# A change to a kernel

A Trainium2 kernel in Tile. Each change is traced through the code before it is run; then its result is given, and at the end why.

## The inputs

From the reference program:

~~~python
D_MODEL = 1024
BATCH = 1
SEQ = 2048
DEPTH = 1
HEAD_DIM = 64
ATT_WIDTH = D_MODEL // 2
N_ATT_HEADS = ATT_WIDTH // HEAD_DIM
DIL_PATTERNS = ((128, 1), (512, 4), (2048, 16))
POOL_WIDTH = D_MODEL - ATT_WIDTH
POOL_WINDOWS = (2, 4, 8, 16)
N_POOL_GROUPS = len(POOL_WINDOWS)
POOL_GROUP_DIM = POOL_WIDTH // N_POOL_GROUPS
IN_WIDTH = 3 * ATT_WIDTH + POOL_WIDTH
MIX_WIDTH = ATT_WIDTH + POOL_WIDTH
D_FF = ((8 * D_MODEL // 3 + 127) // 128) * 128
CONV_WIDTH = 3
PLE_DIM = 256
EPS = 1e-6
kernel_name = "hybrid_dilated_attn_multiscale_pool_block"
_drawn_inputs = setup_inputs
def setup_inputs(seed: int = 0) -> dict:
    key = jax.random.key(seed)
    ks = jax.random.split(key, 20)
    f32 = jnp.float32
    def nrm(k, shape, scale):
        return jax.random.normal(k, shape, f32) * scale
    return {
        "x": nrm(ks[0], (BATCH, SEQ, D_MODEL), 1.0),
        "p": nrm(ks[1], (DEPTH, BATCH, SEQ, PLE_DIM), 1.0),
        "ln_mix": 1.0 + nrm(ks[2], (DEPTH, D_MODEL), 0.02),
        "w_in": nrm(ks[3], (DEPTH, D_MODEL, IN_WIDTH), D_MODEL ** -0.5),
        "pool_w": nrm(ks[4], (DEPTH, N_POOL_GROUPS, POOL_GROUP_DIM, POOL_GROUP_DIM), POOL_GROUP_DIM ** -0.5),
        "pool_scale": 1.0 + nrm(ks[5], (DEPTH, POOL_WIDTH), 0.1),
        "w_out": nrm(ks[6], (DEPTH, MIX_WIDTH, D_MODEL), MIX_WIDTH ** -0.5),
        "ln_ffn": 1.0 + nrm(ks[7], (DEPTH, D_MODEL), 0.02),
        "w_up": nrm(ks[8], (DEPTH, D_MODEL, 2 * D_FF), D_MODEL ** -0.5),
        "conv_w": nrm(ks[9], (DEPTH, CONV_WIDTH, 2 * D_FF), CONV_WIDTH ** -0.5),
        "conv_b": nrm(ks[10], (DEPTH, 2 * D_FF), 0.02),
        "w_down": nrm(ks[11], (DEPTH, D_FF, D_MODEL), D_FF ** -0.5),
        "ln_ple": 1.0 + nrm(ks[12], (DEPTH, D_MODEL), 0.02),
        "w_ple_gate": nrm(ks[13], (DEPTH, D_MODEL, D_MODEL), D_MODEL ** -0.5),
        "w_ple": nrm(ks[14], (DEPTH, PLE_DIM, D_MODEL), PLE_DIM ** -0.5),
        "ln_final": 1.0 + nrm(ks[15], (D_MODEL,), 0.02),
    }
def setup_inputs(seed=0):
    import zlib
    import numpy as np
    out = dict(_drawn_inputs(seed))
    spreads = {}
    factors = {'ln_mix': 4.524, 'ln_ffn': 4.694, 'conv_b': 4.798, 'ln_ple': 8.0, 'ln_final': 2.861}
    for name, (base, spread) in spreads.items():
        noise = np.random.default_rng([zlib.crc32(name.encode()), seed]).standard_normal(out[name].shape)
        drawn = base * np.exp(spread * noise) if base else spread * noise
        out[name] = __import__('jax').numpy.asarray(drawn.astype(out[name].dtype))
    for name, factor in factors.items():
        out[name] = (out[name] * factor).astype(out[name].dtype)
    return out
~~~

## The kernel

This version passes the check below. Parts that the changes do not touch are left out, as marked.

~~~python
import math
from contextlib import ExitStack
import concourse.bass as bass
import concourse.tile as tile
from concourse import mybir
from concourse.masks import make_identity
from concourse._compat import with_exitstack
F32 = mybir.dt.float32
F32R = mybir.dt.float32r
AF = mybir.ActivationFunctionType
ALU = mybir.AluOpType
PSUM = bass.MemoryType.PSUM
DRAM = bass.MemoryType.DRAM
P = 128
D = 1024
KD = D // P
S = 2048
H = 8
DH = 64
NPAIR = H // 2
FF = 2816
NF = FF // P
CH = 512
NCH = S // CH
NQ = S // P
PLE = 256
KP = PLE // P
EPS = 1e-6
BIG = 3.0e38
QSCALE = -(DH ** -0.5)
WINDOWS = (2, 4, 8, 16)
V_MIX, V_FFN, V_PLE, V_FIN = 0, 8, 16, 24
V_PS = 32
V_CW = 36
V_CB = V_CW + 3 * 2 * NF
V_N = V_CB + 2 * NF
CFG = {"tt": 2, "ee": 2, 'ord': [['B', 0], ['M', 0], ['N', 0], ['S', 1], ['o', 7], ['F', 0], ['h', 2], ['nm', 0], ['fm', 0], ['l', 2], ['T', 1], ['V', 6], ['W', 6], ['ne', 0], ['fe', 0]], 'perm': [3, 2, 1, 0], 'fp': [[0], [1], [2], [3]], 'np': [[0, -1], [1], [2], [3]], 'm': [9, 10, 13, 4, 6, 7]}
class Shared:
    pass
def fp(ap):
    return ap.bitcast(F32)
def rdma(nc, dst, src):
    nc.sync.dma_start(fp(dst) if dst.dtype == F32R else dst, fp(src) if src.dtype == F32R else src)
class Ticker:
    def __init__(self):
        self.todo = []
    def later(self, n, fn):
        self.todo.append([n, fn])
    def tick(self):
        due = []
        for e in self.todo:
            e[0] -= 1
            if e[0] <= 0:
                due.append(e)
        for e in due:
            self.todo.remove(e)
            e[1]()
    def flush(self):
        while self.todo:
            self.tick()
def split(nc, hi, lo, src, low=None):
    nc.scalar.copy(hi, src)
    (low or nc.gpsimd).tensor_tensor(lo, src, fp(hi), op=ALU.subtract)
def mm3(nc, ps, wh, wl, ah, al, first, last):
    nc.tensor.matmul(ps, wh, ah, start=first, stop=False)
    nc.tensor.matmul(ps, wh, al, start=False, stop=False)
    nc.tensor.matmul(ps, wl, ah, start=False, stop=last)
def rms_scale(nc, g, st, acc, n=CH):
    nj = n // P
    accs = acc if isinstance(acc, list) else [acc]
    for j in range(nj):
        for i, a in enumerate(accs):
            nc.tensor.matmul(
                st[:, j : j + 1], a[:, j * P : (j + 1) * P], g.ones, start=i == 0, stop=i == len(accs) - 1
            )
    return inv_root(nc, g, st, nj)
def inv_root(nc, g, st, nj):
    ms = g.tiny.tile([P, 4], F32, tag="ms", bufs=2, name="ms")
    nc.scalar.activation(ms[:, :nj], st[:, :nj], AF.Identity, bias=g.eps, scale=1.0 / D)
    pw = g.tiny.tile([P, 4], F32, tag="pw", bufs=8, name="pw")
    nc.gpsimd.tensor_tensor(pw[:, :nj], ms[:, :nj], g.mhalf[:, :nj], op=ALU.pow)
    return pw
def spread_prep(nc, g, pool, pw, n=CH):
    nj = n // P
    ph = g.tiny.tile([P, 4], F32R, tag="ph", bufs=2, name="ph")
    pl = g.tiny.tile([P, 4], F32, tag="pl", bufs=2, name="pl")
# ... lines 87 to 89 left out
    for part in (fp(ph), pl):
# ... lines 91 to 99 left out
def spread(nc, pool, g, bc, dgs, n=CH):
    nj = n // P
    for i, dg in enumerate(dgs):
        nc.tensor.matmul(bc[:, :n], g.onesr, dg[:, :nj].rearrange("p a b -> p (a b)"), start=i == 0, stop=i == 1)
    if pool is None:
        return bc
    inv = pool.tile([P, CH], F32, tag="inv", bufs=1, name="inv")
    nc.scalar.copy(inv[:, :n], bc[:, :n])
    return inv
def add_square(nc, pool, acc, src, first, nsq=1, tile=None, eng=None):
    n = src.shape[-1]
    if first:
        nc.scalar.activation(acc[:, :n], src, AF.Square)
    else:
        sq = fp(tile("sq")) if tile else pool.tile([P, CH], F32, tag="sq", bufs=nsq, name="sq")
        if eng:
            eng.tensor_tensor(sq[:, :n], src, src, op=ALU.mult)
        else:
            nc.scalar.activation(sq[:, :n], src, AF.Square)
        nc.vector.tensor_tensor(acc[:, :n], acc[:, :n], sq[:, :n], op=ALU.add)
def normed(nc, g, hi, lo, src, inv, col, eng=None):
    gain = g.vec[:, col : col + 1]
    (eng or nc.vector).tensor_tensor(src, src, inv, op=ALU.mult)
    nc.scalar.activation(hi, src, AF.Copy, scale=gain)
    nc.vector.scalar_tensor_tensor(lo, src, gain, fp(hi), op0=ALU.mult, op1=ALU.subtract)
ACFG = dict(nk=3, sc=5, ml=[[1,3,5,11],[1,3,5,7]], pq=[], ph=[1,2,4,8], fi=1, mn=[1,2],ld=4, lu=2, la=3, a0=1, low=[[[1, 0], [1, 1], [1, 1], [0, 0]], [[0, 0]] * 4, [[0, 0]] * 4], man=("PE", "ACT", "DVE", "POOL"))
EN = dict(PE=mybir.EngineType.PE, ACT=mybir.EngineType.Activation, DVE=mybir.EngineType.DVE, POOL=mybir.EngineType.Pool)
def phase_project(tc, g, xT, w_in, pool_w, rcnt):
    nc = tc.nc
    tk = g.ticker
    NZ, NV = 6, 3
    chunks = [(0, 256), (256, 256)] + [(t, CH) for t in range(CH, S, CH)]
    with ExitStack() as ctx:
        wres = ctx.enter_context(tc.tile_pool(name="a_w", bufs=1, reuse_waits="tile"))
        sb = ctx.enter_context(tc.tile_pool(name="a_sb", bufs=1, reuse_waits="tile"))
        psum = ctx.enter_context(tc.tile_pool(name="a_ps", bufs=6, space=PSUM, reuse_waits="tile"))
        psum1 = ctx.enter_context(tc.tile_pool(name="a_ps1", bufs=1, space=PSUM, reuse_waits="tile"))
        def small(name):
            return sb.tile([P, CH], F32, tag="raw", bufs=3, name=name)
        def zt(name):
            return sb.tile([P, CH], F32R, tag="z", bufs=NZ, name=name)
        def zpair(name, n):
            a = zt(name + "h")
            if 2 * n <= CH:
                return a[:, :n], a[:, n : 2 * n]
            return a[:, :n], zt(name + "l")[:, :n]
        g.f32r_tile = lambda pool: pool.tile([P, CH], F32R, tag="z", bufs=NZ, name="dg")
        def fetch(c, grp, k):
            i = (grp * KD + k) % 3 if c == 0 and grp < 3 else 0
            tag, bufs = (("raw", 3), ("wuh", 3), ("wul", 3))[i]
            raw = sb.tile([P, 512], F32R if i else F32, tag=tag, bufs=bufs, name=f"wr{grp}_{k}")
            raw = fp(raw) if i else raw
            nc.sync.dma_start(raw, w_in[k * P : (k + 1) * P, grp * 512 : (grp + 1) * 512])
            return raw
        def load_w(pool, raw, grp, k, tag, bufs, low=None):
            hi = pool.tile([P, 512], F32R, tag=tag + "h", bufs=bufs, name=f"wh{grp}_{k}")
            lo = pool.tile([P, 512], F32R, tag=tag + "l", bufs=bufs, name=f"wl{grp}_{k}")
            split(nc, hi, lo, raw, low)
            return hi, lo
        pw_h = sb.tile([P, 4, P], F32R, tag="pwh", name="pw_h")
        pw_l = sb.tile([P, 4, P], F32R, tag="pwl", name="pw_l")
        rc = sb.tile([P, 4, 16], F32, tag="rc", name="rc")
        tails = [sb.tile([P, 15], F32, tag=f"tail{q}", name=f"tail{q}") for q in range(4)]
        held = {}
        def loads(c):
# ... lines 165 to 167 left out
            st.acc = sb.tile([P, CH], F32, tag="acc", name="acc")
            for hf in range(2):
                xt = sb.tile([P, 4, CH], F32, tag="x", bufs=2, name=f"x{c}_{hf}")
# ... lines 171 to 178 left out
        def square(st, k):
            eng = nc.gpsimd if st is first and k % 2 else None
            add_square(nc, sb, st.acc, st.xs[k][:, : st.n], k == 0, 1, zt if st is first else None, eng)
        def scale(st):
            st.pw = rms_scale(nc, g, psum1.tile([P, CH], F32, tag="st", name="st"), st.acc, st.n)
            st.dgs = spread_prep(nc, g, sb, st.pw, st.n)
        def spread_(st):
            st.inv = spread(nc, None, g, psum1.tile([P, CH], F32, tag="st", name="bc"), st.dgs, st.n)[:, : st.n]
        def norm_a(st, k):
            xk = st.xs[k][:, : st.n]
            nc.vector.tensor_tensor(xk, xk, st.inv[:, : st.n], op=ALU.mult)
        def norm_b(st, k):
            hi = sb.tile([P, CH], F32R, tag="hnh", bufs=KD, name=f"hnh{k}")
            lo = sb.tile([P, CH], F32R, tag="hnl", bufs=KD, name=f"hnl{k}")
            n = st.n
            st.hn.append((hi[:, :n], lo[:, :n]))
            gain = g.vec[:, V_MIX + k : V_MIX + k + 1]
            nc.scalar.activation(hi[:, :n], st.xs[k][:, :n], AF.Copy, scale=gain)
            st.low = lambda: nc.vector.scalar_tensor_tensor(
                lo[:, :n], st.xs[k][:, :n], gain, fp(hi[:, :n]), op0=ALU.mult, op1=ALU.subtract
            )
# ... lines 200 to 203 left out
        def fetch_to(i):
            while fetched[0] < len(wants) and wants[fetched[0]][0] <= i:
                _, c, grp, k = wants[fetched[0]]
                raws[c, grp, k] = fetch(c, grp, k)
                fetched[0] += 1
# ... lines 209 to 229 left out
        for c, (t0, n) in enumerate(chunks):
# ... lines 231 to 233 left out
            for gi, grp in enumerate((0, 1, 2, 3) if not final else (0, 1, 3, 2)):
# ... lines 235 to 238 left out
                ps = [psum.tile([P, CH], F32, tag="b1", name=f"z{c}_{grp}_{j}") for j in range(nt)]
# ... lines 240 to 285 left out
                def by_inv():
                    if unscaled:
                        pu = ps[unscaled.pop(0)][:, :n]
                        nc.vector.tensor_tensor(pu, pu, inv, op=ALU.mult)
                by_inv()
                for j in range(nt):
# ... lines 292 to 313 left out
                    elif grp == 2:
                        vt = sb.tile([P, H, 2, DH], F32R, tag="vt", bufs=NV, name="vt")
# ... lines 316 to 333 left out
def by_residue(t):
    return t.rearrange("p (r j) -> p r j", r=4)
def residues(t, t0, n):
    c, j0 = t0 // CH, t0 % CH // 4
    return t[:, c, :, j0 : j0 + n // 4]
def pool_branch(nc, g, sb, psum, c, q, ps, t0, n, tail, rc, pw_h, pw_l, zpair, final):
    HALO = 15
    w = WINDOWS[q]
    cs = slice(t0, t0 + n)
    u = sb.tile([P, HALO + CH], F32, tag="u", bufs=3, name="u")
# ... lines 344 to 350 left out
    def means():
        cur, first, have, i = u, 0, 1, 0
        while have < w:
            nxt = sb.tile([P, HALO + CH], F32, tag=("sa", "sb")[i % 2], name="ws")
# ... lines 355 to 370 left out
        def rest():
            nc.vector.tensor_tensor(dlo, dl, fp(dh), op=ALU.subtract)
            g.ticker.later(1 if final else ACFG["fi"], lambda: finish(dh, dlo))
# ... lines 374 to 377 left out
    def finish(dh, dlo):
        py = psum.tile([P, CH], F32, tag="py", name="py")[:, :n]
        mm3(nc, py, pw_h[:, q, :], pw_l[:, q, :], dh, dlo, True, True)
        sc = g.vec[:, V_PS + q : V_PS + q + 1]
        hi, lo = zpair("m", n)
        def emit():
            nc.scalar.activation(hi, py, AF.Copy, scale=sc)
            nc.vector.scalar_tensor_tensor(lo, py, sc, fp(hi), op0=ALU.mult, op1=ALU.subtract)
            nc.gpsimd.dma_start(fp(g.mh[4 + q][:, cs]), fp(hi))
            nc.gpsimd.dma_start(fp(g.ml[4 + q][:, cs]), fp(lo))
        g.ticker.later(1, emit)
    g.ticker.later(ACFG["ml"][1 if final else 0][q], means)
def tokens(t, n):
    return t[:, n // 4, :, 32 * (n % 4) : 32 * (n % 4) + 32]
def two_tiles(t, n):
    c, m = divmod(n, 4)
    if m:
        return t[:, c, :, 32 * m - 32 : 32 * m + 32].rearrange("p r (b j) -> p b r j", b=2)
    flat = t.rearrange("p c r j -> p (c r j)")
    a = (c - 1) * CH + 96
    return flat[:, a : a + 2 * 416].rearrange("p (b s j) -> p b s j", b=2, j=32)[:, :, 0:13:4, :]
def phase_attention(tc, g, mx, near_b, far_b):
    nc = tc.nc
    NS = H * NQ
    with ExitStack() as ctx:
        sb = ctx.enter_context(tc.tile_pool(name="b_sb", bufs=1, reuse_waits="tile"))
        ps_n = ctx.enter_context(tc.tile_pool(name="b_n", bufs=1, space=PSUM, reuse_waits="tile"))
        ps_f = ctx.enter_context(tc.tile_pool(name="b_f", bufs=2, space=PSUM, reuse_waits="tile"))
        ps_t = ctx.enter_context(tc.tile_pool(name="b_t", bufs=2, space=PSUM, reuse_waits="tile"))
        ps_o = ctx.enter_context(tc.tile_pool(name="b_o", bufs=1, space=PSUM, reuse_waits="tile"))
        heads, steps, groups, pairs = {}, {}, {}, {}
        def load_qk(h):
# ... lines 410 to 412 left out
            t.qhh = sb.tile([P, S], F32R, tag="qhh", bufs=2, name=f"qhh{h}")
            t.qll = sb.tile([P, S], F32R, tag="qll", bufs=2, name=f"qll{h}")
            t.qr = t.qhh.rearrange("p (c r) -> p r c", r=4)
            t.qlr = t.qll.rearrange("p (c r) -> p r c", r=4)
            t.ks = sb.tile([P, NCH, 4, P], F32R, tag="ks", bufs=2, name=f"ks{h}")
            t.nb = sb.tile([P, 256], F32, tag="nb", bufs=2, name=f"nb{h}")
            t.fb = sb.tile([P, 512], F32, tag="fb", bufs=2, name=f"fb{h}")
# ... lines 420 to 427 left out
        def load_v(h):
# ... lines 429 to 433 left out
            for q in range(4):
                v1 = sb.tile([P, 4, P], F32R, tag="v1", bufs=7, name=f"v1_{h}_{q}")
                v3 = sb.tile([P, 4, P], F32R, tag="v3", bufs=6, name=f"v3_{h}_{q}")
# ... lines 437 to 441 left out
        def begin(s):
            h, n = divmod(s, NQ)
            if s % (2 * NQ) == 0:
                pt = pairs[h // 2] = Shared()
                pt.st1 = mx.tile([P, 2, 2, NQ], F32, tag="st1", bufs=2, name="st1")
                pt.st3 = mx.tile([P, 4, 2, 2, 4], F32, tag="st3", bufs=2, name="st3")
                pt.s1 = mx.tile([P, S], F32, tag="s1", bufs=2, name="s1")
                pt.s3 = mx.tile([P, 4, CH], F32, tag="s3", bufs=2, name="s3")
            st = steps[s] = Shared()
            st.n = n = n - n % 4 + CFG["perm"][n % 4]
            st.t, st.pt, st.e = heads[h], pairs[h // 2], h % 2
            st.r, st.i = divmod(n, 4)
            st.nb, st.nf = min(n, 1) + 1, st.i + 1
            st.wn, st.wf = st.nb * P, st.nf * P
            st.ns, st.fs = slice(256 - st.wn, 256), slice(256, 256 + st.wf)
            st.nm1, st.nm3 = st.pt.st1[:, 0, st.e, n : n + 1], st.pt.st3[:, st.r, 0, st.e, st.i : st.i + 1]
            st.d1, st.d3 = st.pt.st1[:, 1, st.e, n : n + 1], st.pt.st3[:, st.r, 1, st.e, st.i : st.i + 1]
            st.tt = sb.tile([P, 768], F32, tag="tt", bufs=CFG["tt"], name="tt")
            st.ee = sb.tile([P, 768], F32, tag="ee", bufs=CFG["ee"], name="ee")
        def far_scores(s):
            st = steps[s]
            t = st.t
            st.fv = ps_f.tile([P, CH], F32, tag="f", name="sf")[:, : st.wf]
            keys = t.ks[:, : st.nf, st.r, :]
            cl = slice(st.i * P, (st.i + 1) * P)
            nc.tensor.matmul(st.fv, t.qr[:, st.r, cl], keys, start=True, stop=False)
            nc.tensor.matmul(st.fv, t.qlr[:, st.r, cl], keys, start=False, stop=True)
        def near_scores(s):
            st = steps[s]
            t, n = st.t, st.n
            if s == 0:
                near_bank.append(ps_n.tile([P, CH], F32, tag="n", name="sn"))
            st.nv = near_bank[0][:, (s % 2) * 256 : (s % 2) * 256 + st.wn]
            keys = tokens(t.ks, n) if st.nb == 1 else two_tiles(t.ks, n)
            qs = slice(n * P, (n + 1) * P)
            nc.tensor.matmul(st.nv, t.qhh[:, qs], keys, start=True, stop=False, skip_group_check=True)
            nc.tensor.matmul(st.nv, t.qll[:, qs], keys, start=False, stop=True, skip_group_check=True)
        def near_max(s):
            st = steps[s]
            nc.vector.tensor_tensor_reduce(
                st.tt[:, st.ns], st.nv, st.t.nb[:, 256 - st.wn :], 1.0, BIG, ALU.add, ALU.min, st.nm1
            )
        def far_max(s):
            st = steps[s]
            nc.vector.tensor_tensor_reduce(
                st.tt[:, st.fs], st.fv, st.t.fb[:, 512 - st.wf :], 1.0, BIG, ALU.add, ALU.min, st.nm3
            )
        def near_exp(s):
            st = steps[s]
            nc.scalar.activation(st.ee[:, st.ns], st.tt[:, st.ns], AF.Exp, bias=st.nm1, scale=-1.0, accum_out=st.d1)
        def far_exp(s):
            st = steps[s]
            nc.scalar.activation(st.ee[:, st.fs], st.tt[:, st.fs], AF.Exp, bias=st.nm3, scale=-1.0, accum_out=st.d3)
        def turn(s):
            st = steps[s]
            st.tp = ps_t.tile([P, 1024], F32, tag="t", name="tp")
            for b in range(2 - st.nb, 2 + st.nf):
                bs = slice(b * P, (b + 1) * P)
                nc.tensor.transpose(st.tp[:, bs], st.ee[:, bs], g.ident)
        def high(s):
            if s % 4 == 0:
                gr = groups[s // 4] = Shared()
                gr.h = sb.tile([P, 24, P], F32R, tag="pth", bufs=2, name="pth")
                gr.l = sb.tile([P, 24, P], F32R, tag="ptl", bufs=2, name="ptl")
            gr, st = groups[s // 4], steps[s]
            a, z = 2 - st.nb, 2 + st.nf
            b0 = 6 * st.i
            st.src = st.tp[:, a * P : z * P]
            st.dh = gr.h[:, b0 + a : b0 + z, :].rearrange("p a b -> p (a b)")
            st.dl = gr.l[:, b0 + a : b0 + z, :].rearrange("p a b -> p (a b)")
            nc.scalar.copy(st.dh, st.src)
        def low(s):
            st = steps.pop(s)
            nc.vector.tensor_tensor(st.dl, st.src, fp(st.dh), op=ALU.subtract)
        def near_pv(gi, kbs, first):
            gr, t, q0 = groups[gi], heads[gi // 4], 4 * (gi % 4)
            for kb in kbs:
                if q0 + kb < 0:
                    continue
                m0, m1 = max(0, kb), min(3, kb + 1)
                b0, b1 = 6 * m0 + kb - m0 + 1, 6 * m1 + kb - m1 + 1
                kt = q0 + kb
                for pt in (gr.h, gr.l):
                    nc.tensor.matmul(
                        gr.o[:, m0 * P : (m1 + 1) * P],
                        t.v1[kt // 4][:, kt % 4, :],
                        pt[:, b0 : b1 + 1 : 5, :],
# ... lines 529 to 533 left out
        def far_pv(gi, kbs, first):
            gr, t = groups[gi], heads[gi // 4]
            for kb in kbs:
                for pt in (gr.h, gr.l):
                    nc.tensor.matmul(
                        gr.o[:, kb * P :],
                        t.v3[gi % 4][:, kb, :],
                        pt[:, 6 * kb + 2 + kb : 21 + kb : 6, :],
                        start=first,
# ... lines 543 to 546 left out
        def halves_sum(dst, o, e):
            mine = slice(DH * e, DH * e + DH)
            other = slice(DH * (1 - e), DH * (1 - e) + DH)
            ev = sb.tile([P, CH], F32, tag="ev", bufs=2, name="ev")
            nc.scalar.copy(ev[mine], o[other])
            nc.vector.tensor_tensor(dst, o[mine], ev[mine], op=ALU.add)
        def values(v):
            gi, part = v // 4, v % 4
            gr = groups[gi]
            if part % 2 == 0:
                gr.o = ps_o.tile([P, CH], F32, tag="o", name="o")
            if part < 2:
                far_pv(gi, CFG["fp"][2 * part], part == 0)
            else:
                near_pv(gi, CFG["np"][2 * part - 4], part == 2)
        def values_b(v):
            gi, part = v // 4, v % 4
            if part < 2:
                far_pv(gi, CFG["fp"][2 * part + 1], False)
            else:
                near_pv(gi, CFG["np"][2 * part - 3], False)
        def fold(v):
# ... lines 569 to 574 left out
            mine = slice(DH * e, DH * e + DH)
            if part == 1:
                halves_sum(pt.s3[mine, q, :], gr.o, e)
            else:
                halves_sum(pt.s1[mine, q * CH : (q + 1) * CH], gr.o, e)
                groups.pop(gi)
        def stats(s):
            if (s + 1) % (2 * NQ) == 0:
                pr = s // (2 * NQ)
                mix_stats(nc, g, mx, ps_t, pr, pairs[pr])
        def mix(s):
            for pr in range(NPAIR - 1):
                d = s - (pr + 1) * 2 * NQ
                if d == CFG["m"][0]:
                    mix_lift(nc, g, mx, pairs[pr])
                if d == CFG["m"][1]:
                    mix_weights(nc, g, mx, pr, pairs[pr])
                for c in range(NCH):
                    if d == CFG["m"][2] + CFG["m"][3] * c:
                        mix_fetch(nc, g, mx, nc.gpsimd, pr, pairs[pr], c)
                    if d == CFG["m"][2] + CFG["m"][3] * c + CFG["m"][4]:
                        mix_products(nc, g, mx, nc.gpsimd, pairs[pr], c)
                    if d == CFG["m"][2] + CFG["m"][3] * c + CFG["m"][5]:
                        mix_store(nc, g, mx, nc.gpsimd, nc.gpsimd, pr, pairs[pr], c)
        near_bank = []
        with tc.manual_schedule(engines=set(EN.values())):
# ... lines 601 to 620 left out
def mix_stats(nc, g, sb, psum, pr, pt):
    tp = psum.tile([P, 1024], F32, tag="t", name="tps")
    nc.tensor.transpose(tp[:64, :P], pt.st1.rearrange("p a e n -> p (a e n)"), g.ident)
    far = tp[:16, CH:].rearrange("p (c r) -> p r c", r=4)
    for r in range(4):
        nc.tensor.transpose(far[:, r, :], pt.st3[:, r].rearrange("p a e i -> p (a e i)"), g.ident)
    sx = sb.tile([64, P], F32, tag="sx", name="sx")
    nc.vector.tensor_copy(sx, tp[:64, :P])
    sy = sb.tile([16, CH], F32, tag="sy", name="sy")
    nc.vector.tensor_copy(sy, tp[:16, CH:])
    q = nc.gpsimd
    q.dma_start(g.std[pr], sx)
    q.dma_start(g.stf[pr], sy)
    pt.sn = sb.tile([P, 2, 2, 16], F32, tag="sn", name="sn")
    pt.sf = sb.tile([P, 2, 2, 16], F32, tag="sf", name="sf")
    q.dma_start(
        pt.sn.rearrange("p a e r -> p (a e) r"),
        g.std[pr].rearrange("(ae n) q -> ae (n q)", n=NQ).rearrange("ae (i r) -> i ae r", r=16),
    )
    q.dma_start(
        pt.sf.rearrange("p a e r -> p (a e) r"),
        g.stf[pr].rearrange("(ae n) q -> ae (n q)", n=4).rearrange("ae (i r) -> i ae r", r=16),
    )
def mix_lift(nc, g, sb, pt):
    sn, st3 = pt.sn, pt.sf
    lo = sb.tile([P, 2, 16], F32, tag="lo", name="lo")
    nc.vector.tensor_tensor(lo, sn[:, 0], st3[:, 0], op=ALU.min)
    pt.wts = sb.tile([P, 2, 2, 16], F32, tag="wts", name="wts")
    ex = sb.tile([P, 2, 2, 16], F32, tag="ex", name="ex")
    nc.vector.tensor_tensor(ex[:, 0], lo, sn[:, 0], op=ALU.subtract)
    nc.vector.tensor_tensor(ex[:, 1], lo, st3[:, 0], op=ALU.subtract)
    nc.scalar.activation(pt.wts, ex, AF.Exp)
def mix_weights(nc, g, sb, pr, pt):
    sn, st3, wts = pt.sn, pt.sf, pt.wts
    dn = sb.tile([P, 2, 2, 16], F32, tag="dn", name="dn")
    nc.vector.tensor_tensor(dn[:, 0], wts[:, 0], sn[:, 1], op=ALU.mult)
    nc.vector.tensor_tensor(dn[:, 1], wts[:, 1], st3[:, 1], op=ALU.mult)
    nc.vector.tensor_tensor(dn[:, 0], dn[:, 0], dn[:, 1], op=ALU.add)
    rs = sb.tile([P, 2, 16], F32, tag="rs", name="rs")
    nc.vector.reciprocal(rs, dn[:, 0])
    nc.vector.tensor_tensor(wts, wts, rs[:, None, :, :].to_broadcast([P, 2, 2, 16]), op=ALU.mult)
    nc.gpsimd.dma_start(
        g.wd[pr].rearrange("ae (i r) -> i ae r", r=16), wts.rearrange("p a e r -> p (a e) r")
    )
def mix_fetch(nc, g, sb, q, pr, pt, c, bufs=NCH):
    cs = slice(c * CH, (c + 1) * CH)
    wb = []
    for a in range(2):
        w = sb.tile([P, CH], F32, tag=f"wb{a}", bufs=bufs, name=f"wb{a}")
        q.dma_start(w, g.wd[pr][2 * a : 2 * a + 2, None, cs].to_broadcast([2, DH, CH]))
        wb.append(w)
    pt.__dict__.setdefault("wb", {})[c] = wb
def mix_products(nc, g, sb, eng, pt, c):
    cs = slice(c * CH, (c + 1) * CH)
    wb = pt.wb.pop(c)
    m1 = sb.tile([P, CH], F32, tag="m1", bufs=1, name="m1")
    m3 = sb.tile([P, CH], F32, tag="m3", bufs=1, name="m3")
    eng.tensor_tensor(m1, pt.s1[:, cs], wb[0], op=ALU.mult)
    eng.tensor_tensor(
        m3.rearrange("p (i r) -> p i r", r=4),
        pt.s3.rearrange("p r i -> p i r")[:, c * P : c * P + P, :],
        wb[1].rearrange("p (i r) -> p i r", r=4),
        op=ALU.mult,
    )
    eng.tensor_tensor(m1, m1, m3, op=ALU.add)
    pt.m1 = m1
def mix_split(nc, eng, pt, hi, lo):
    nc.vector.tensor_copy(hi, pt.m1)
    eng.tensor_tensor(lo, pt.m1, fp(hi), op=ALU.subtract)
def mix_store(nc, g, sb, eng, q, pr, pt, c):
    cs = slice(c * CH, (c + 1) * CH)
    hi = sb.tile([P, CH], F32R, tag="ah", bufs=1, name="ah")
    lo = sb.tile([P, CH], F32R, tag="al", bufs=1, name="al")
    mix_split(nc, eng, pt, hi, lo)
    q.dma_start(fp(g.mh[pr][:, cs]), fp(hi))
    q.dma_start(fp(g.ml[pr][:, cs]), fp(lo))
def phase_rest(tc, g, mxs, mx, last_pair, xT, pT, w_out, w_up, w_down, w_gate, w_ple, outT):
    nc = tc.nc
    tk = g.ticker
    NW = 5
    with ExitStack() as ctx:
        sb = ctx.enter_context(tc.tile_pool(name="c_sb", bufs=1, reuse_waits="tile"))
        ps2 = ctx.enter_context(tc.tile_pool(name="c_ps2", bufs=2, space=PSUM, reuse_waits="tile"))
        psum = ctx.enter_context(tc.tile_pool(name="c_ps1", bufs=4, space=PSUM, reuse_waits="tile"))
        def bank(name):
            return psum.tile([P, CH], F32, tag="b1", name=name)
        def bank2(name):
            return ps2.tile([P, 1024], F32, tag="b2", name=name)
        def load_w(src, name, low=None):
            raw = sb.tile([P, 1024], F32, tag="raw", bufs=2, name="r" + name)
            nc.sync.dma_start(raw, src)
            hi = sb.tile([P, 1024], F32R, tag="wh", bufs=NW, name="h" + name)
            lo = sb.tile([P, 1024], F32R, tag="wl", bufs=NW, name="l" + name)
            split(nc, hi, lo, raw, low)
            return hi, lo
        def load_w2(pool, src, name, low=None):
            raw = sb.tile([P, 1024], F32, tag="raw", bufs=2, name="r" + name)
            nc.sync.dma_start(raw, src)
            hi = pool.tile([P, 1024], F32R, tag="xh", bufs=3, name="h" + name)
            lo = pool.tile([P, 1024], F32R, tag="xl", bufs=3, name="l" + name)
            split(nc, hi, lo, raw, low)
            return hi, lo
        g.f32r_tile = lambda pool: pool.tile([P, CH], F32R, tag="dg", bufs=2, name="dg")
        def new_acc():
            return sb.tile([P, CH], F32, tag="acc", bufs=2, name="acc")
        hn2 = {}
        stat = [bank2]
        rows = lambda w, k: w[k * P : (k + 1) * P, :]
        cctx = ExitStack()
        cb = cctx.enter_context(tc.tile_pool(name="c_c", bufs=1, reuse_waits="tile"))
        ks = [4, 5, 6, 7, 0, 1, 2, 3]
        wo = {}
        with tc.manual_schedule(engines={mybir.EngineType.DVE, mybir.EngineType.Activation}):
            for i, k in enumerate(ks):
                if i == 4:
                    mix_lift(nc, g, mx, last_pair)
                    mix_weights(nc, g, mx, NPAIR - 1, last_pair)
                    for cc in range(NCH):
                        mix_fetch(nc, g, mx, nc.scalar, NPAIR - 1, last_pair, cc)
                low = nc.vector
                wo[k] = load_w(rows(w_out, k), f"wo{k}", low) if i < NW else load_w2(cb, rows(w_out, k), f"wo{k}", low)
        hnp = None
        def hn_tiles(c, k):
            hi = hnp.tile([P, CH], F32R, tag="hnh", bufs=16, name=f"hnh{c}_{k}")
            lo = hnp.tile([P, CH], F32R, tag="hnl", bufs=16, name=f"hnl{c}_{k}")
            return hi, lo
        def mix_tiles(c, k):
            mh = cb.tile([P, CH], F32R, tag="mh", bufs=8, name=f"mh{c}_{k}")
            ml = cb.tile([P, CH], F32R, tag="ml", bufs=8, name=f"ml{c}_{k}")
            return mh, ml
        def load_mix(c, k):
            cs = slice(c * CH, (c + 1) * CH)
            mh, ml = mix_tiles(c, k)
            rdma(nc, mh, g.mh[k][:, cs])
            rdma(nc, ml, g.ml[k][:, cs])
            return mh, ml
        def out_norm(c, acc, hs):
            def one():
                g.pw[c] = rms_scale(nc, g, stat[0]("st"), acc)
                if c < 2:
                    dgs = spread_prep(nc, g, sb, g.pw[c])
                    tk.later(2, lambda: two(dgs))
            def two(dgs):
                inv = spread(nc, sb, g, bank2("bc"), dgs)
                for k in range(KD):
                    hn2[c, k] = hn_tiles(c, k)
                    normed(nc, g, *hn2[c, k], hs[k], inv, V_FFN + k)
            tk.later(4, one)
        for c in range(NCH):
# ... lines 770 to 774 left out
            pss = []
            def part(grp, kk):
                for k in kk:
                    for j in range(4):
                        js = slice((4 * grp + j) * P, (4 * grp + j + 1) * P)
                        mm3(nc, pss[grp][j], wo[k][0][:, js], wo[k][1][:, js], *mix[k], k == ks[0], k == ks[-1])
                    tk.tick()
            def begin(grp):
                if grp == 0:
                    pss.append([bank(f"o{c}_{j}") for j in range(4)])
                else:
                    two = [bank2(f"o{c}_{4 + 2 * j}") for j in range(2)]
                    pss.append([two[j // 2][:, (j % 2) * CH : (j % 2 + 1) * CH] for j in range(4)])
                for j in range(4):
                    x = cb.tile([P, CH], F32, tag="xh1", bufs=10, name=f"xc{c}")
                    nc.sync.dma_start(x, xT[4 * grp + j, :, cs])
                    xs.append(x)
            def end(grp):
                for j in range(4):
                    jj = 4 * grp + j
                    nc.vector.tensor_tensor(xs[jj], pss[grp][j], xs[jj], op=ALU.add)
                    nc.scalar.dma_start(g.h1[jj][:, cs], xs[jj])
                    add_square(nc, sb, acc, xs[jj], jj == 0)
                    hs.append(xs[jj])
            if c == 0:
                for grp in range(2):
                    begin(grp)
                    part(grp, ks[:7])
                for cc in range(NCH):
                    mix_products(nc, g, mx, nc.vector, last_pair, cc)
                    if cc == 0:
                        mix[ks[7]] = mix_tiles(c, ks[7])
                        mix_split(nc, nc.vector, last_pair, *mix[ks[7]])
                    else:
                        mix_store(nc, g, mx, nc.vector, nc.scalar, NPAIR - 1, last_pair, cc)
                mxs.close()
                hnp = ctx.enter_context(tc.tile_pool(name="c_hn", bufs=1, side="right", reuse_waits="tile"))
                for grp in range(2):
                    part(grp, ks[7:])
                    end(grp)
            else:
                for grp in range(2):
                    begin(grp)
                    part(grp, ks)
                    end(grp)
# ... lines 820 to 823 left out
        fb = fctx.enter_context(tc.tile_pool(name="c_f", bufs=1, reuse_waits="tile"))
# ... lines 825 to 834 left out
        def ahead(n):
            while nload[0] < min(n, len(order)):
                kind, half, i = key = order[nload[0]]
                src = {"u": lambda: w_up[i], "d": lambda: rows(w_down, i), "g": lambda: rows(w_gate, i)}[kind]()
                units[key] = load_w(src, f"{kind}{half}_{i}")
                nload[0] += 1
        used = [0]
        def unit(*key):
            used[0] += 1
            ahead(used[0] + 2)
            return units.pop(key)
        halo, late, between = [], [], []
        def conv(dst, ps, f, half):
            if not halo:
                hl = fb.tile([P, 192], F32, tag="halo", name="halo")
# ... lines 850 to 852 left out
            W = 1024
# ... lines 854 to 862 left out
        def up(f, half, first):
# ... lines 864 to 867 left out
            for w, c in turns:
# ... lines 869 to 878 left out
                if c == 1:
                    y = fb.tile([P, 1024], F32, tag="y", bufs=3, name="y")
# ... lines 881 to 884 left out
            ah = fb.tile([P, 1024], F32R, tag="ah", bufs=4, name="ah")
            al = fb.tile([P, 1024], F32R, tag="al", bufs=4, name="al")
            split(nc, ah, al, ys[0])
            return ah, al
        def down(fs, acts, hs, half, done=None):
            wd = [unit("d", half, f) for f in fs]
            for c in range(2):
# ... lines 892 to 904 left out
        def renorm(dgs, src, cs, key, col, n=CH):
            inv = spread(nc, sb, g, bank("bc"), dgs, n)
            def one(k):
                hn2[key, k] = hn_tiles(key, k)
                tmp = fb.tile([P, CH], F32, tag="nt", bufs=2, name="nt")
                nc.scalar.dma_start(tmp, src[k][:, cs])
                normed(nc, g, *hn2[key, k], tmp, inv, col + k, nc.gpsimd)
            between.extend(lambda k=k: one(k) for k in range(KD))
        def chunk(c):
            return slice(c * CH, (c + 1) * CH)
        hss = [[[], []], [[], []]]
        def load_h(half, c, j):
            ht = fb.tile([P, CH], F32, tag="h", bufs=16, name=f"h{half}_{c}_{j}")
            nc.sync.dma_start(ht, g.h1[j][:, chunk(2 * half + c)])
            hss[half][c].append(ht)
        for half in range(2):
# ... lines 921 to 950 left out
            def square(c, j, half=half, accs=accs, hs=hs):
                add_square(
                    nc, sb, accs[c], hs[c][j], j == 0, 1, lambda name: fb.tile([P, CH], F32, tag="nt", bufs=2, name=name)
                )
                if j == KD - 1:
                    def fin(row=4 + 2 * half + c, acc=accs[c]):
                        g.pw[row] = rms_scale(nc, g, stat[0]("st"), acc)
                    tk.later(3, fin)
            def done(c, j, half=half, hs=hs, square=square):
                nc.scalar.dma_start(g.h2[j][:, chunk(2 * half + c)], hs[c][j])
                if half == 0:
                    late.append(lambda: (square(c, j), load_h(1, c, j)))
                else:
                    square(c, j)
# ... lines 965 to 967 left out
        db = ctx.enter_context(tc.tile_pool(name="c_d", bufs=1, reuse_waits="tile"))
# ... lines 969 to 972 left out
        for k in range(KP):
            raw = sb.tile([P, 1024], F32, tag="raw", bufs=2, name="rwp")
            nc.sync.dma_start(raw, rows(w_ple, k))
            hi = db.tile([P, 1024], F32R, tag="wph", bufs=2, name="wph")
            lo = db.tile([P, 1024], F32R, tag="wpl", bufs=2, name="wpl")
            split(nc, hi, lo, raw, nc.vector if k % 2 else None)
            wp.append((hi, lo))
        HF = CH // 2
        pieces = [(c * CH, CH, 0, 4 + c) for c in range(3)] + [(3 * CH, HF, 0, 7), (3 * CH + HF, HF, HF, 7)]
        def norm3(i):
            t0, n, off, row = pieces[i]
            n = CH
            dgs = spread_prep(nc, g, sb, g.pw[row])
            def rest():
                inv = spread(nc, sb, g, bank2("bc"), dgs)
                for k in range(KD):
                    hn2[row, k] = hn_tiles(row, k)
                    tmp = db.tile([P, CH], F32, tag="nt", bufs=3, name="nt")
                    nc.sync.dma_start(tmp, g.h2[k][:, t0 : t0 + n])
                    normed(nc, g, *hn2[row, k], tmp, inv, V_PLE + k)
            tk.later(2, rest)
        for i, (t0, n, off, row) in enumerate(pieces):
            cs = slice(t0, t0 + n)
            pp = []
            for k in range(KP):
                raw = db.tile([P, CH], F32, tag="nt", bufs=3, name="praw")[:, :n]
                nc.sync.dma_start(raw, pT[k, :, cs])
                hi = db.tile([P, CH], F32R, tag="pph", bufs=2, name="pph")[:, :n]
                lo = db.tile([P, CH], F32R, tag="ppl", bufs=2, name="ppl")[:, :n]
# ... lines 1002 to 1006 left out
            def gate(k, j, gp):
                js = slice(j * P, (j + 1) * P)
                hn = [a[:, off : off + n] for a in hn2[row, k]]
                mm3(nc, gp, wg[k][0][:, js], wg[k][1][:, js], *hn, k == 0, k == KD - 1)
            def embed(j, pl):
                js = slice(j * P, (j + 1) * P)
                for k in range(KP):
                    mm3(nc, pl, wp[k][0][:, js], wp[k][1][:, js], *pp[k], k == 0, k == KP - 1)
            def close(j, gp, pl):
                o = j * n % CH
                if o == 0:
                    whole.append(db.tile([P, CH], F32, tag="h3", bufs=11, name="h3"))
                ht = whole[-1][:, o : o + n]
                nc.sync.dma_start(ht, g.h2[j][:, cs])
                hs.append(ht)
                sg = db.tile([P, CH], F32, tag="sg", bufs=2, name="sg")[:, :n]
                nc.scalar.activation(sg, gp, AF.Sigmoid)
                nc.vector.tensor_tensor(sg, sg, pl, op=ALU.mult)
                nc.vector.tensor_tensor(ht, ht, sg, op=ALU.add)
                if last and j == KD - 1:
                    sq = db.tile([P, CH], F32, tag="nt", bufs=3, name="sq")[:, :n]
                    nc.scalar.activation(sq, ht, AF.Square)
                    sqs.append(sq)
                else:
                    add_square(nc, sb, acc, ht, j == 0)
# ... lines 1032 to 1058 left out
            def one(n=n, acc=acc, hs=hs, cs=cs, sqs=sqs, whole=whole):
                dgs = spread_prep(nc, g, sb, rms_scale(nc, g, bank2("st"), [acc] + sqs, n), n)
                tk.later(1, lambda: two_(n, dgs, hs, cs, whole))
# ... lines 1062 to 1064 left out
                def scaled(j):
                    gain = g.vec[:, V_FIN + j : V_FIN + j + 1]
                    nc.vector.scalar_tensor_tensor(hs[j], hs[j], gain, inv, op0=ALU.mult, op1=ALU.mult)
                    if j % m == m - 1:
                        nc.scalar.dma_start(
                            outT[j - m + 1 : j + 1, :, cs].rearrange("j p t -> p j t"),
                            whole[j // m].rearrange("p (j t) -> p j t", j=m),
                        )
# ... lines 1073 to 1077 left out
def tile_layer(ctx, tc, xT, pT, vec, w_in, pool_w, w_out, w_up, w_down, w_gate, w_ple, near_b, far_b, rcnt, outT, upto=9):
    nc = tc.nc
    g = Shared()
    cst = ctx.enter_context(tc.tile_pool(name="cst", bufs=1))
    dr = ctx.enter_context(tc.tile_pool(name="dr", bufs=1, space=DRAM))
    g.ident = cst.tile([P, P], F32, tag="ident", name="ident")
    make_identity(nc, g.ident)
    g.onesr = cst.tile([P, P], F32R, tag="onesr", name="onesr")
    g.ones = cst.tile([P, 16], F32, tag="ones", name="ones")[:, :1]
    nc.gpsimd.memset(g.ones, 1.0)
    nc.vector.tensor_copy(g.onesr, g.ones.to_broadcast([P, P]))
    g.tiny = ctx.enter_context(tc.tile_pool(name="tiny", bufs=1))
    g.pw = {}
    g.mhalf = cst.tile([P, 4], F32, tag="mhalf", name="mhalf")
    nc.gpsimd.memset(g.mhalf, -0.5)
    right = ctx.enter_context(tc.tile_pool(name="right", bufs=1, side="right"))
    g.eps = right.tile([P, 56], F32, tag="eps", name="eps")[:, :1]
    nc.gpsimd.memset(g.eps, EPS)
    g.vec = cst.tile([P, V_N], F32, tag="vec", name="vec")
    nc.scalar.dma_start(g.vec, vec)
    def per(n, shape, dt, name):
        return [dr.tile(shape, dt, tag=f"{name}{i}", name=f"{name}{i}") for i in range(n)]
# ... lines 1100 to 1103 left out
    g.vn = dr.tile([NQ, 4, P // 4, H, 2, DH], F32R, tag="vn", name="vn")
    g.vf = dr.tile([4, NQ, P // 4, H, 2, DH], F32R, tag="vf", name="vf")
# ... lines 1106 to 1113 left out
    with tc.manual_schedule(engines={mybir.EngineType.PE}):
        with tc.manual_schedule(engines={EN[e] for e in ACFG["man"]}):
            phase_project(tc, g, xT, w_in, pool_w, rcnt)
        if upto > 1:
            mxs = ExitStack()
            mx = mxs.enter_context(tc.tile_pool(name="b_mx", bufs=1, side="right", reuse_waits="tile"))
# ... lines 1120 to 1125 left out
_INS = ["xT", "pT", "vec", "w_in", "pool_w", "w_out", "w_up", "w_down", "w_gate", "w_ple", "near_b", "far_b", "rcnt"]
# ... lines 1127 to 1130 left out
    def cols(a):
        return c(np.asarray(a).reshape(-1, P).T)
    by_r = np.arange(P).reshape(P // 4, 4).T.ravel()
    near = np.full((H, P, 256), BIG, f)
    far = np.full((H, P, 512), BIG, f)
# ... lines 1136 to 1142 left out
        near[h] = np.where((dn >= 0) & (dn <= P), sl * dn, BIG).astype(f)[:, np.r_[by_r, P + by_r]]
        b = 4 * sl * df - np.where(two & three, math.log(2.0), 0.0)
        far[h] = np.where(two | three, b, BIG).astype(f)
# ... lines 1146 to 1166 left out
def kernel(**inputs):
# ... lines 1168 to 1173 left out
    for name in _INS:
        a = laid[name]
        arrays[f"in_{name}_dram"] = a
        args.append(nc.dram_tensor(f"in_{name}_dram", a.shape, mybir.dt.from_np(a.dtype), kind="ExternalInput").ap())
    out = nc.dram_tensor("out_0_dram", (KD, P, S), F32, kind="ExternalOutput").ap()
# ... lines 1179 to 1183 left out
~~~

## The check

Each version is built for the chip and then run in the instruction-level simulator with its race detector on. The run must end, and the outputs must be finite and agree with the reference within bounds. A version can fail by a data race, a semaphore race, a deadlock, NaN or inf, wrong values, a read of memory that it has not written, or a refusal by the build. The simulator fills memory that was never written with NaN and refuses most reads of bytes that still belong to an earlier tile. Tile gives a tile its slot at its first write; tiles of one tag take their slots in the order in which the code first writes them, while other ready work may be reordered; a deadlock over slots is found when the kernel is built.

## Change 1, to the kernel above

~~~diff
--- before.py
+++ after.py
@@ -501,11 +501,11 @@
         def high(s):
             if s % 4 == 0:
                 gr = groups[s // 4] = Shared()
-                gr.h = sb.tile([P, 24, P], F32R, tag="pth", bufs=2, name="pth")
-                gr.l = sb.tile([P, 24, P], F32R, tag="ptl", bufs=2, name="ptl")
+                gr.h = sb.tile([P, 21, P], F32R, tag="pth", bufs=2, name="pth")
+                gr.l = sb.tile([P, 21, P], F32R, tag="ptl", bufs=2, name="ptl")
             gr, st = groups[s // 4], steps[s]
             a, z = 2 - st.nb, 2 + st.nf
-            b0 = 6 * st.i
+            b0 = 5 * st.i
             st.src = st.tp[:, a * P : z * P]
             st.dh = gr.h[:, b0 + a : b0 + z, :].rearrange("p a b -> p (a b)")
             st.dl = gr.l[:, b0 + a : b0 + z, :].rearrange("p a b -> p (a b)")
@@ -519,13 +519,13 @@
                 if q0 + kb < 0:
                     continue
                 m0, m1 = max(0, kb), min(3, kb + 1)
-                b0, b1 = 6 * m0 + kb - m0 + 1, 6 * m1 + kb - m1 + 1
+                b0, b1 = 4 * m0 + kb + 1, 4 * m1 + kb + 1
                 kt = q0 + kb
                 for pt in (gr.h, gr.l):
                     nc.tensor.matmul(
                         gr.o[:, m0 * P : (m1 + 1) * P],
                         t.v1[kt // 4][:, kt % 4, :],
-                        pt[:, b0 : b1 + 1 : 5, :],
+                        pt[:, b0 : b1 + 1 : 4, :],
                         start=first,
                         stop=False,
                         skip_group_check=True,
@@ -538,7 +538,7 @@
                     nc.tensor.matmul(
                         gr.o[:, kb * P :],
                         t.v3[gi % 4][:, kb, :],
-                        pt[:, 6 * kb + 2 + kb : 21 + kb : 6, :],
+                        pt[:, 6 * kb + 2 : 18 + kb : 5, :],
                         start=first,
                         stop=False,
                         skip_group_check=True,
@@ -581,8 +581,17 @@
         def stats(s):
             if (s + 1) % (2 * NQ) == 0:
                 pr = s // (2 * NQ)
-                mix_stats(nc, g, mx, ps_t, pr, pairs[pr])
+                if pr < NPAIR - 1:
+                    mix_stats(nc, g, mx, ps_t, pr, pairs[pr])
+                else:
+                    last_near(nc, g, mx, ps_t, pairs[pr])
         def mix(s):
+            if s == NS + 2:
+                last_far(nc, g, mx, ps_t, pairs[NPAIR - 1])
+            if s == NS + 3:
+                last_lift(nc, g, mx, pairs[NPAIR - 1])
+            if s == NS + 4:
+                last_weights(nc, g, mx, pairs[NPAIR - 1])
             for pr in range(NPAIR - 1):
                 d = s - (pr + 1) * 2 * NQ
                 if d == CFG["m"][0]:
@@ -641,6 +650,52 @@
         pt.sf.rearrange("p a e r -> p (a e) r"),
         g.stf[pr].rearrange("(ae n) q -> ae (n q)", n=4).rearrange("ae (i r) -> i ae r", r=16),
     )
+def last_near(nc, g, sb, psum, pt):
+    sel = sb.tile([8, NCH, 2, DH], F32R, tag="sel", name="sel")
+    for c in range(NCH):
+        nc.vector.tensor_copy(sel[:, c], g.ident[:8, c : 8 : NCH, None].to_broadcast([8, 2, DH]))
+    pt.sel = sel
+    pt.nf = sb.tile([8, 2, 2, CH], F32, tag="nf", name="nf")
+    near = psum.tile([P, 1024], F32, tag="t", name="tpn")
+    for a in range(2):
+        for m in range(4):
+            nc.tensor.transpose(
+                near[:8, a * CH + m * P : a * CH + (m + 1) * P],
+                pt.st1[:, a].rearrange("p e (i m) -> p m e i", m=4)[:, m],
+                g.ident,
+            )
+    nc.vector.tensor_copy(pt.nf[:, 0].rearrange("p a t -> p (a t)"), near[:8])
+def last_far(nc, g, sb, psum, pt):
+    far = psum.tile([P, 1024], F32, tag="t", name="tpf")
+    for a in range(2):
+        out = far[:8, a * CH : (a + 1) * CH].rearrange("p (j r) -> p r j", r=4)
+        for r in range(4):
+            nc.tensor.transpose(out[:, r, :], pt.st3[:, r, a].rearrange("p e i -> p (e i)"), g.ident)
+    nc.scalar.copy(pt.nf[:, 1].rearrange("p a t -> p (a t)"), far[:8])
+def last_lift(nc, g, sb, pt):
+    nf = pt.nf
+    lo = pt.lo = sb.tile([P, CH], F32, tag="m1", bufs=1, name="lo")[:8]
+    nc.vector.tensor_tensor(lo, nf[:, 0, 0], nf[:, 1, 0], op=ALU.min)
+    nc.vector.tensor_tensor(nf[:, :, 0], lo[:, None, :].to_broadcast([8, 2, CH]), nf[:, :, 0], op=ALU.subtract)
+    nc.scalar.activation(nf[:, :, 0], nf[:, :, 0], AF.Exp)
+def last_weights(nc, g, sb, pt):
+    nf, lo = pt.nf, pt.lo
+    nc.vector.tensor_tensor(nf[:, :, 1], nf[:, :, 0], nf[:, :, 1], op=ALU.mult)
+    nc.vector.tensor_tensor(lo, nf[:, 0, 1], nf[:, 1, 1], op=ALU.add)
+    nc.vector.reciprocal(lo, lo)
+    nc.vector.tensor_tensor(nf[:, :, 0], nf[:, :, 0], lo[:, None, :].to_broadcast([8, 2, CH]), op=ALU.mult)
+    pt.w = []
+    for x in range(2):
+        hi, low = (sb.tile([P, CH], F32R, tag=f"wb{y}", bufs=2, name=f"w{y}")[:8] for y in range(2))
+        nc.scalar.copy(hi, nf[:, x, 0])
+        nc.vector.tensor_tensor(low, nf[:, x, 0], fp(hi), op=ALU.subtract)
+        pt.w.append((hi, low))
+def last_fetch(nc, ps, pt, c):
+    sel = pt.sel[:, c].rearrange("p e d -> p (e d)")
+    for x in range(2):
+        for i, w in enumerate(pt.w[x]):
+            nc.tensor.matmul(ps[:, x * CH : (x + 1) * CH], sel, w, start=i == 0, stop=i == 1)
+    pt.__dict__.setdefault("wb", {})[c] = [ps[:, x * CH : (x + 1) * CH] for x in range(2)]
 def mix_lift(nc, g, sb, pt):
     sn, st3 = pt.sn, pt.sf
     lo = sb.tile([P, 2, 16], F32, tag="lo", name="lo")
@@ -662,7 +717,7 @@
     nc.gpsimd.dma_start(
         g.wd[pr].rearrange("ae (i r) -> i ae r", r=16), wts.rearrange("p a e r -> p (a e) r")
     )
-def mix_fetch(nc, g, sb, q, pr, pt, c, bufs=NCH):
+def mix_fetch(nc, g, sb, q, pr, pt, c, bufs=2):
     cs = slice(c * CH, (c + 1) * CH)
     wb = []
     for a in range(2):
@@ -689,8 +744,8 @@
     eng.tensor_tensor(lo, pt.m1, fp(hi), op=ALU.subtract)
 def mix_store(nc, g, sb, eng, q, pr, pt, c):
     cs = slice(c * CH, (c + 1) * CH)
-    hi = sb.tile([P, CH], F32R, tag="ah", bufs=1, name="ah")
-    lo = sb.tile([P, CH], F32R, tag="al", bufs=1, name="al")
+    hi = sb.tile([P, CH], F32R, tag="ah", bufs=2, name="ah")
+    lo = sb.tile([P, CH], F32R, tag="al", bufs=2, name="al")
     mix_split(nc, eng, pt, hi, lo)
     q.dma_start(fp(g.mh[pr][:, cs]), fp(hi))
     q.dma_start(fp(g.ml[pr][:, cs]), fp(lo))
@@ -730,15 +785,12 @@
         cb = cctx.enter_context(tc.tile_pool(name="c_c", bufs=1, reuse_waits="tile"))
         ks = [4, 5, 6, 7, 0, 1, 2, 3]
         wo = {}
-        with tc.manual_schedule(engines={mybir.EngineType.DVE, mybir.EngineType.Activation}):
-            for i, k in enumerate(ks):
-                if i == 4:
-                    mix_lift(nc, g, mx, last_pair)
-                    mix_weights(nc, g, mx, NPAIR - 1, last_pair)
-                    for cc in range(NCH):
-                        mix_fetch(nc, g, mx, nc.scalar, NPAIR - 1, last_pair, cc)
-                low = nc.vector
-                wo[k] = load_w(rows(w_out, k), f"wo{k}", low) if i < NW else load_w2(cb, rows(w_out, k), f"wo{k}", low)
+        def load_wo(k):
+            name = f"wo{k}"
+            if k in ks[:NW]:
+                wo[k] = load_w(rows(w_out, k), name, nc.vector)
+            else:
+                wo[k] = load_w2(cb, rows(w_out, k), name, nc.vector)
         hnp = None
         def hn_tiles(c, k):
             hi = hnp.tile([P, CH], F32R, tag="hnh", bufs=16, name=f"hnh{c}_{k}")
@@ -797,16 +849,35 @@
                     add_square(nc, sb, acc, xs[jj], jj == 0)
                     hs.append(xs[jj])
             if c == 0:
-                for grp in range(2):
-                    begin(grp)
-                    part(grp, ks[:7])
-                for cc in range(NCH):
-                    mix_products(nc, g, mx, nc.vector, last_pair, cc)
-                    if cc == 0:
-                        mix[ks[7]] = mix_tiles(c, ks[7])
-                        mix_split(nc, nc.vector, last_pair, *mix[ks[7]])
-                    else:
-                        mix_store(nc, g, mx, nc.vector, nc.scalar, NPAIR - 1, last_pair, cc)
+                with tc.manual_schedule(engines={EN["DVE"], EN["ACT"]}):
+                    def mixed(cc):
+                        mix_products(nc, g, mx, nc.vector, last_pair, cc)
+                        if cc == 0:
+                            mix[ks[7]] = mix_tiles(c, ks[7])
+                            mix_split(nc, nc.vector, last_pair, *mix[ks[7]])
+                        else:
+                            mix_store(nc, g, mx, nc.vector, nc.scalar, NPAIR - 1, last_pair, cc)
+                    load_wo(ks[0])
+                    for cc in range(2):
+                        last_fetch(nc, bank2("wb"), last_pair, cc)
+                    begin(0)
+                    mixed(0)
+                    load_wo(ks[1])
+                    part(0, ks[:1])
+                    last_fetch(nc, bank2("wb"), last_pair, 2)
+                    mixed(1)
+                    load_wo(ks[2])
+                    part(0, ks[1:2])
+                    mixed(2)
+                    last_fetch(nc, bank2("wb"), last_pair, 3)
+                    load_wo(ks[3])
+                    part(0, ks[2:3])
+                    mixed(3)
+                    for k in ks[4:]:
+                        load_wo(k)
+                    part(0, ks[3:7])
+                    begin(1)
+                    part(1, ks[:7])
                 mxs.close()
                 hnp = ctx.enter_context(tc.tile_pool(name="c_hn", bufs=1, side="right", reuse_waits="tile"))
                 for grp in range(2):
~~~

### Trace

1. The diff, hunk by hunk.
 - `high`: `pth`/`ptl` shrink from 24 to 21 blocks, and the base goes from `6*st.i` to `5*st.i`.
 - `near_pv`, `far_pv`: new block slices with strides 4 and 5.
 - `stats`/`mix`: the last pair calls `last_near`, then `last_far`, `last_lift`, `last_weights` at s = NS+2, +3, +4.
 - New functions: tags `sel`, `nf`; shared tags `m1`, `wb0`, `wb1`; PSUM tag `t`; `last_fetch` writes PSUM tiles from the caller.
 - `mix_fetch` bufs NCH to 2; `ah`/`al` in `mix_store` 1 to 2.
 - `phase_rest`: the preload block becomes `load_wo`; at c == 0 the last pair's mixing is interleaved with `part(0, ...)`, and `bank2("wb")` is added.

2. Do the 21 blocks overlap or run over? Step i writes blocks 5i+a to 5i+2+i: i=0 gives 0..2, i=1 5..8, i=2 10..14, i=3 15..20. They are disjoint, and 20 is the last index of 21.
 - Near: key kb of tile m sits at 5m+(kb-m+1) = 4m+kb+1. For kb=-1, m0=m1=0 gives 0; kb=1 gives m=1,2 and blocks 6 and 10, where 10 is block 0 of step 2; kb=3 gives 16 = 15+1.
 - Far: tile m, key kb sits at 5m+2+kb. The slice starts at 6kb+2 and steps by 5; its last element is 17+kb. kb=0 gives 2,7,12,17; kb=3 gives 20 alone. The counts 4-kb match `gr.o[:, kb*P:]`. Every block read is one that `high` and `low` wrote.

3. Do the calls at NS+2 to NS+4 occur? The driving loop is among the left-out lines. The old `mix` already needs s=128=NS (pr=2, c=3: 96+13+12+7), and `['o', 7]` needs trips past NS+5. The printed lines therefore support `mix` running at NS+4, though its gating is unseen.

4. Are the statistics complete and in the right place? `nm`, `ne`, `fm`, `fe` have offset 0, and `S` has offset 1, so st1 is full at loop NS and st3 is full by NS+2.
 - Near: n=4i+m, so `"p e (i m) -> p m e i"` at m puts row e*4+i, columns m*128+q: chunk i, natural token.
 - Far: token 512i+4p+r lands in row e*4+i, column 4p+r through `(j r) -> p r j`. Both agree.
 - Four transposes per `a` cover 512 columns of one bank, twice, so `near[:8]` and `far[:8]` are wholly written before the copies. The near input is a [128,2,4] access, strides 16 and 4, a legal element pattern; whether the builder's `transpose` accepts three dimensions is not shown.

5. Is the arithmetic the old one? `nf[:, x, 0]` holds negated maxima; lo=min, then exp(lo - nf), as in `mix_lift`. The denominators are in `nf[:, x, 1]`; product, sum, reciprocal and scaling follow. In-place operands coincide exactly, element for element.
 - `sel[:, c]` copies `ident[:8, c:8:4]`, so row e*4+c is 1 for columns e*64+d. The matmul with K=8 gives output partition e*64+d the weight of head e in chunk c, the layout of `pt.s1`. hi plus low restores fp32 precision.
 - Each x is one 512-column bank with its own start flag, so no group clears another's written bits (the Trainium skill's PSUM page: a first matmul clears a whole bank by quadrant).

6. Are the new operands legal? `mix_products` on `nc.vector` now multiplies SBUF s1/s3 by PSUM wb, one PSUM input each; the third operation is all SBUF. The Trainium skill allows VectorE at most one PSUM tensor input. GpSimd still gets SBUF wb for pairs 0 to 2, because only the last pair's `wb` comes from `last_fetch`. Legal.

7. Slots in `mx`. With `wb` bufs=2: fetches at d=13,17,21,25, products at 19,23,27,31. The c=2 fetch at 21 follows the product at 19, and c=3 at 25 follows 23. The weights take both slots at 132, after the product at s=127. `lo` takes `m1` at 131, after the last `mix_store` at 128; its last read is in `last_weights`, before `mixed(0)` needs `m1`. The tag order holds.

8. PSUM tag `t`, two slots: at loop NS tpn stands where `tps` stood before. tpf comes at NS+2, after `high` and `low` of the final step at NS+1. No wait points forward.

9. Can the c == 0 block deadlock over `b2`? First writes run wb0, wb1, wb2, wb3, then the two tiles of `begin(1)`.
 - wb0 and wb1 fill both slots. wb2 needs `mixed(0)`, whose DVE work needs only wb0 and the first `load_wo`. wb3 needs `mixed(1)`, which is traced before it. `begin(1)` needs `mixed(2)` and `mixed(3)`, also earlier.
 - On DVE, `mixed(3)` wants the `ah` slot of `mixed(1)`; that store's DMA is issued on ACT within `mixed(1)`, after data that DVE has already made.
 - `raw` (2 slots): each third load waits on the splits of an earlier `load_wo`. No cycle appears.
 - `wo` names: ks[0], ks[1], ks[2] are loaded before their `part`, ks[3] to ks[7] before `part(0, ks[3:7])`. `mix[ks[7]]` is set in `mixed(0)` and read only in `part(grp, ks[7:])`. Lines 770 to 774, which fill the other `mix` entries, are left out.

10. Space. In attention, `mx` changes by -8192 (wb) +4096 (ah, al) +2048 (sel) +8192 (nf) = +6144; pth/ptl change by 4 × 1536 = -6144. Net zero.
 - In `phase_rest` before `mxs.close()`: `mx` is 1024 (st1, st3) + 32768 (s1, s3) + 2560 (sx, sy) + 1536 (small) + 8192 + 4096 + 8192 + 2048 + 8192 = 68608. `c_c` is 24576+32768+20480 = 77824. `c_sb` is 8192+40960+4096+4096+2048+2048 = 61440. Constants, `tiny` and `eps` are about 2656. The total is 210528 against about 212992 (208 KiB), which leaves about 2.4 KiB, provided the left-out lines add no tile there.

11. What went with the removed block? The last pair's `sn`, `sf`, `g.wd[3]` and their DMAs lose both writers and readers together. All uses of `sel`, `w`, s1 and s3 are traced before `mxs.close()`, so each tile of the `c_hn` pool waits on those that use its bytes.

12. Weighing. No printed line yields a fault. The riskiest new access is the DVE read of the `bank2("wb")` PSUM weights while PE refills the slots; it is closed by the fetches of 2 and 3 waiting for the slots that `mixed(0)` and `mixed(1)` free. Residual doubts are the three-dimensional transpose input, the thin space margin and the unseen loop bound. The forecast is a pass.

Verdict before the run: it passes the check (chance of passing: 83 in 100).

### Result

The version passed the check. It also gave the right result on a Trainium2 chip.

## Why change 1 passed

A near version deadlocked:

~~~text
DeadlockException: Deadlock detected!
Tile tpf_7408 (needed by I-7413, InstMatmult from kernel.py::664) is waiting for a slot of tag 't' of pool 'b_t' (bufs=2); all of that tag's slots are held by tp_7384, tpn_7407.
If the tiles on a line above must be live at the same time, raise bufs= for their tag or give some of them another tag.
  line 1242, in kernel: with tile.TileContext(nc) as tc:
~~~

From that version to this one:

~~~diff
--- before.py
+++ after.py
@@ -582,9 +582,14 @@
             if (s + 1) % (2 * NQ) == 0:
                 pr = s // (2 * NQ)
-                (mix_stats if pr < NPAIR - 1 else last_stats)(nc, g, mx, ps_t, pr, pairs[pr])
+                if pr < NPAIR - 1:
+                    mix_stats(nc, g, mx, ps_t, pr, pairs[pr])
+                else:
+                    last_near(nc, g, mx, ps_t, pairs[pr])
         def mix(s):
-            if s == NS + 1:
+            if s == NS + 2:
+                last_far(nc, g, mx, ps_t, pairs[NPAIR - 1])
+            if s == NS + 3:
                 last_lift(nc, g, mx, pairs[NPAIR - 1])
-            if s == NS + 2:
+            if s == NS + 4:
                 last_weights(nc, g, mx, pairs[NPAIR - 1])
             for pr in range(NPAIR - 1):
@@ -646,5 +651,5 @@
         g.stf[pr].rearrange("(ae n) q -> ae (n q)", n=4).rearrange("ae (i r) -> i ae r", r=16),
     )
-def last_stats(nc, g, sb, psum, pr, pt):
+def last_near(nc, g, sb, psum, pt):
     sel = sb.tile([8, NCH, 2, DH], F32R, tag="sel", name="sel")
     for c in range(NCH):
@@ -652,5 +657,5 @@
     pt.sel = sel
     pt.nf = sb.tile([8, 2, 2, CH], F32, tag="nf", name="nf")
-    near, far = (psum.tile([P, 1024], F32, tag="t", name=f"tp{x}") for x in "nf")
+    near = psum.tile([P, 1024], F32, tag="t", name="tpn")
     for a in range(2):
         for m in range(4):
@@ -660,8 +665,11 @@
                 g.ident,
             )
+    nc.vector.tensor_copy(pt.nf[:, 0].rearrange("p a t -> p (a t)"), near[:8])
+def last_far(nc, g, sb, psum, pt):
+    far = psum.tile([P, 1024], F32, tag="t", name="tpf")
+    for a in range(2):
         out = far[:8, a * CH : (a + 1) * CH].rearrange("p (j r) -> p r j", r=4)
         for r in range(4):
             nc.tensor.transpose(out[:, r, :], pt.st3[:, r, a].rearrange("p e i -> p (e i)"), g.ident)
-    nc.vector.tensor_copy(pt.nf[:, 0].rearrange("p a t -> p (a t)"), near[:8])
     nc.scalar.copy(pt.nf[:, 1].rearrange("p a t -> p (a t)"), far[:8])
 def last_lift(nc, g, sb, pt):
~~~

The place nearest to breaking was the PSUM tag `t` of pool `b_t`, `bufs=2`, at the end of attention. Each step's `turn` puts `tp` there, and its slot is free only after `high` and `low` have read it.

In the near version `last_stats` took two tiles of that tag in one call, `near, far = (psum.tile(...) for x in "nf")`. The message says `tpf_7408` waited while `tp_7384` and `tpn_7407` held both slots. The reader that frees `tpn` is `nc.vector.tensor_copy(... near[:8])`. It reads all of `near[:8]`, and in the shared loop over `a` the near transposes for a=1 stood on PE after the far transposes for a=0, so under the manual order it could not help them. The release of `tp_7384` most likely hung on a `high` or `low` that the manual order puts later in the same or a following trip; the message does not name that pair.

The passing version takes one tile per call. `last_near` ends with its own copy out of `near`, and `last_far` is called at `if s == NS + 2:`, when the earlier `tp` tiles have been read. The statistics thus hold one `t` tile at a time, as `mix_stats` does for the other pairs.

The rule, that a tile waits for a slot of its tag to be released, comes from the message. The lift and the weights move two trips later each, to NS+3 and NS+4, so they still follow the copy of `far`.

The trace in hindsight. The forecast was right. Step 8 decided it: one `t` tile at loop NS "where `tps` stood before", the second at NS+2.

Step 10's "Constants, `tiny` and `eps` are about 2656" holds once each tile is padded to a multiple of 32 bytes per partition. `g.vec` has V_N = 36+132+44 = 212 columns, 848 bytes, padded to 864; with `ident` and `onesr` 512 each, `ones` 64, `mhalf` 32 and `eps` 224 that is 2208. `tiny` adds 32×(2+8+2+2) = 448, so 2656.

The result settles the three-dimensional transpose input, the space margin and the loop bound. Steps 3, 4, 9 and 10 leaned on left-out lines or an unseen builder rule.

To carry over. When a change adds tiles of a PSUM tag at a pipeline's tail under a manual order, count the tiles of that tag still unread there, and where they and the new tiles exceed `bufs`, check that the reader that frees a slot comes before the next tile's first write.
